# A change to a kernel

A Trainium2 kernel in raw Bass. Each change is traced through the code before it is run; then its result is given, and at the end why.

## The inputs

From the reference program:

~~~python
D_MODEL = 2048
BATCH = 1
SEQ = 128
DEPTH = 2
DEC_BATCH = 1
DEC_SEQ = 256
PAST_LEN = 128
GRID_W = 64
EXPAND = 2
E_MIX = EXPAND * D_MODEL
E_A = E_MIX // 2
E_B = E_MIX - E_A
HEAD_DIM = 128
N_HEADS_A = E_A // HEAD_DIM
NA_ROWS = 8
NA_COLS = 16
NA_QB = 16
NA_KS = NA_QB + NA_COLS
SHORT_CONV = 3
E_C = E_MIX
CONF_CONV = 31
N_EVEN = (DEPTH + 1) // 2
N_ODD = DEPTH // 2
ALPHA = (2.0 * DEPTH) ** 0.25
BETA = (8.0 * DEPTH) ** -0.25
LN_EPS = 1e-5
NEG_BIG = -1e30
kernel_name = "hybrid_natten_shortconv_conformer_dit_step"
_drawn_inputs = setup_inputs
def setup_inputs(seed: int = 0) -> dict:
    key = jax.random.key(seed)
    ks = jax.random.split(key, 24)
    f32 = jnp.float32
    nrm = lambda k, s: jax.random.normal(k, s, f32)
    return {
        "x_prompt": nrm(ks[0], (BATCH, SEQ, D_MODEL)),
        "x_sample": nrm(ks[1], (DEC_BATCH, DEC_SEQ, D_MODEL)),
        "cache_k": nrm(ks[2], (DEC_BATCH, N_EVEN, PAST_LEN, N_HEADS_A, HEAD_DIM)),
        "cache_v": nrm(ks[3], (DEC_BATCH, N_EVEN, PAST_LEN, N_HEADS_A, HEAD_DIM)),
        "c": nrm(ks[4], (DEC_BATCH, D_MODEL)),
        "c_ctx": nrm(ks[5], (D_MODEL,)),
        "w_ada": nrm(ks[6], (DEPTH, D_MODEL, 3 * D_MODEL)) * D_MODEL ** -0.5,
        "b_ada": nrm(ks[7], (DEPTH, 3 * D_MODEL)) * 0.01,
        "ln_g": 1.0 + 0.01 * nrm(ks[8], (DEPTH, D_MODEL)),
        "ln_b": 0.01 * nrm(ks[9], (DEPTH, D_MODEL)),
        "w_in_even": nrm(ks[10], (N_EVEN, D_MODEL, 4 * E_A + 4 * E_B)) * D_MODEL ** -0.5,
        "conv_short_w": nrm(ks[11], (N_EVEN, SHORT_CONV, E_B)) * SHORT_CONV ** -0.5,
        "rpb": 0.02 * nrm(ks[12], (N_EVEN, N_HEADS_A, 2 * NA_ROWS - 1, 2 * NA_COLS - 1)),
        "w_out_even": nrm(ks[13], (N_EVEN, E_MIX, D_MODEL)) * (E_MIX ** -0.5) * BETA,
        "w_in_odd": nrm(ks[14], (N_ODD, D_MODEL, 3 * E_C)) * D_MODEL ** -0.5,
        "conv_conf_w": nrm(ks[15], (N_ODD, CONF_CONV, E_C)) * CONF_CONV ** -0.5,
        "conv_conf_b": 0.01 * nrm(ks[16], (N_ODD, E_C)),
        "ln_conf_g": 1.0 + 0.01 * nrm(ks[17], (N_ODD, E_C)),
        "ln_conf_b": 0.01 * nrm(ks[18], (N_ODD, E_C)),
        "w_out_odd": nrm(ks[19], (N_ODD, E_C, D_MODEL)) * (E_C ** -0.5) * BETA,
    }
def setup_inputs(seed=0):
    import zlib
    import numpy as np
    out = dict(_drawn_inputs(seed))
    spreads = {}
    factors = {'cache_k': 4.48,
     'cache_v': 4.059,
     'b_ada': 5.251,
     'ln_g': 12.908,
     'ln_b': 12.911,
     'rpb': 200.0,
     'conv_conf_b': 23.292,
     'ln_conf_g': 200.0,
     'ln_conf_b': 200.0}
    for name, (base, spread) in spreads.items():
        noise = np.random.default_rng([zlib.crc32(name.encode()), seed]).standard_normal(out[name].shape)
        drawn = base * np.exp(spread * noise) if base else spread * noise
        out[name] = __import__('jax').numpy.asarray(drawn.astype(out[name].dtype))
    for name, factor in factors.items():
        out[name] = (out[name] * factor).astype(out[name].dtype)
    return out
~~~

## The kernel

This version passes the check below. Parts that the changes do not touch are left out, as marked.

~~~python
from contextlib import ExitStack
import concourse.bass as bass
from concourse import mybir
ALU = mybir.AluOpType
ACT = mybir.ActivationFunctionType
AX_X = mybir.AxisListType.X
F32 = mybir.dt.float32
F32R = mybir.dt.float32r
ds = bass.ds
P = 128
D = 2048
KD = D // P
TC, TL = 128, 256
T = TC + TL
E_MIX = 4096
KE = E_MIX // P
HEADS = 16
GRID_W = 64
# ... lines 19 to 22 left out
RPB_R, RPB_C = 2 * NA_ROWS - 1, 2 * NA_COLS - 1
SCALE = float(P) ** -0.5
TAPS = 31
HALO = TAPS // 2
ALPHA = 4.0 ** 0.25
LN_EPS = 1e-5
SLAB_K = 8
RING = 4
# ... lines 31 to 38 left out
class Phase:
    def __init__(self, before, bodies, order, first=0):
        self.bodies, self.order = bodies, order
# ... lines 42 to 44 left out
        self.nraw, self.nw, self.na = len(order), len(self.weights), len(self.maps)
# ... lines 46 to 59 left out
    def w(self, i, k):
        return self.w0 + k + i * self.nw
# ... lines 62 to 65 left out
    def bank(self, i, s):
        n = self.strip0 + s
        return n % RING, n // RING + 1 + i * (self.nstrips // RING)
    def low(self, i, k):
        return k % 2, self.w0 // 2 + k // 2 + i * (self.nw // 2) + 1 + RING // 2
# ... lines 71 to 75 left out
CHUNK = 4 * P
# ... lines 77 to 90 left out
EVEN = Phase(FIRST, HEADS, _order, first=1)
# ... lines 92 to 103 left out
    first = len(ODD_STRIPS)
# ... lines 105 to 107 left out
RAMP = [(k, t) for t in range(6) for k in range(3)] + [(0, 6), (0, 7)] + [(k, t) for t in (6, 7) for k in (1, 2)]
# ... lines 109 to 120 left out
ODD = Phase(OUT0, 1, _order)
ODD_STRIP = {name: s for s, name in enumerate(ODD_STRIPS)}
ODD_LAST = [ODD.weights.index((s, 1)) for s in range(ODD.nstrips)]
PAIRS_ODD = ODD.nw // 2
NORM_FROM = ODD_TAIL // 2 + 5
NORM = {NORM_FROM + n: range(4 * n, 4 * n + 4) for n in range(KE // 4)}
SPLIT = {PAIRS_ODD - 2 + n: range(4 * n, 4 * n + 4) for n in range(KE // 4)}
def odd_ready(n):
    return [(s, name) for s, name in enumerate(ODD_STRIPS) if ODD_LAST[s] in (2 * n - 2, 2 * n - 1)]
OUT1 = Phase(ODD, 4, OUT_SLABS)
EVEN_SECTIONS = [2, 1, 0, 3, 5, 6, 4, 7]
V_, K_, Q_, GA_, CG_, XIN_, BG_, GB_ = range(8)
ADDED = {}
# ... lines 134 to 146 stand in the diff
    def enter(self, i, per):
        self.base += self.k
        self.i, self.per, self.k = i, per, 0
    def leave(self, bodies):
        assert self.k == self.per, (self.k, self.per)
        self.base += self.per * bodies
# ... lines 153 to 156 left out
def program(nc, xT, w_ada, w_in_even, w_out_even, w_in_odd, w_out_odd, params, conf_w, rpb,
            cache_k, cache_v, mask, ident, yT, new_k, new_v):
    ctx = ExitStack()
    with ctx:
        sb = lambda name, shape, dt=F32: nc.alloc_sbuf_tensor(name, [P] + shape, dt)
        sem = lambda name: ctx.enter_context(nc.semaphore(name))
# ... lines 163 to 169 left out
        h_hi = placed("h_hi", [KD, T], F32R, at)
        h_lo = placed("h_lo", [KD, T], F32R, at + KD * T * 4)
        o_hi = placed("o_hi", [KE, T], F32R, at)
        at, _ = arena("mixed", KE * T * 4)
        o = placed("o", [KE, T], F32, at)
        o_lo = placed("o_lo", [KE, T], F32R, at)
        maps = [placed(f"map{m}", [2, CHUNK], F32, at + m * 8 * CHUNK) for m in range(MAP_RING)]
        raw = [sb(f"raw{s}", [SLAB_K, P]) for s in range(RING)]
        raw_flat = [r[:].rearrange("p t n -> p (t n)") for r in raw]
        w_hi = [sb(f"w_hi{s}", [SLAB_K, P], F32R) for s in range(RING)]
        w_lo = [sb(f"w_lo{s}", [SLAB_K, P], F32R) for s in range(RING)]
        par = sb("par", [N_PARAMS])
        cond = sb("cond", [KD, 32])
        mod = sb("mod", [6, KD, 2])
        mod_next = sb("mod_next", [2, KD, 2])
        eyes = sb("eye", [P + 2])
        eye, pick = eyes[:, 0:P], eyes[:, P:P + 2]
        ones = sb("ones", [P])
        at, _ = arena("blocks", 4 * T * 4)
        full = [placed(f"full{e}", [T], F32, at + e * T * 4) for e in range(2)]
        pivot = placed("pivot", [T], F32, at + 2 * T * 4)
        energy = placed("energy", [T], F32, at + 3 * T * 4)
        at, _ = arena("sums", 4 * T * 4)
# ... lines 193 to 198 stand in the diff
        def scratch(name, shape):
            nonlocal at
            n = 4
            for k in shape:
                n *= k
            t = placed(name, shape, F32, at)
# ... lines 205 to 220 left out
        PADW = T + 3 * HALO
# ... lines 222 to 228 left out
        bank = [nc.alloc_psum_tensor(f"bank{b}", [P, 512], F32) for b in range(8)]
        STRIP = bank[0:4]
        B_V, B_S0, B_S1, B_MISC = 4, 5, 6, 7
        acc = [bank[b][:, 0:PADW - 2 * HALO] for b in (B_V, B_MISC)]
        mean_bank, rstd_bank = bank[B_V][:, 0:T], bank[B_MISC][:, 0:T]
# ... lines 234 to 238 left out
        def par_of(name):
            a, b = PARAMS[name]
            return par[:, a:b]
        raw_landed = [sem(f"raw_landed{s}") for s in range(RING)]
        slots_found = sem("slots_found")
        map_landed = [sem(f"map_landed{m}") for m in range(MAP_RING)]
        map_used = sem("map_used")
        hi_ready = sem("hi_ready")
        lo_ready = [sem("lo_ready_even"), sem("lo_ready_odd")]
        slab_used = sem("slab_used")
        ada_used = sem("ada_used")
        bank_free = [sem(f"bank_free{s}") for s in range(RING)]
        x_landed = [sem(f"x_landed{j}") for j in range(GROUPS)]
        eye_landed, params_landed = sem("eye_landed"), sem("params_landed")
        cond_cleared = sem("cond_cleared")
        conf_w_landed = sem("conf_w_landed")
        cond_ready = sem("cond_ready")
        rows_out, turned, mod_ready = sem("rows_out"), sem("turned"), sem("mod_ready")
        gates_stored, gates_landed = [sem(f"gates_stored{e}") for e in range(2)], [sem(f"gates_landed{e}") for e in range(4)]
        consts_ready = sem("consts_ready")
        dve_step = sem("dve_step")
        full_ready, top_ready = sem("full_ready"), sem("top_ready")
        h_ready = sem("h_ready")
        part_turned, part_summed = sem("part_turned"), sem("part_summed")
        att_T, att_S, att_PT, att_O = (sem(n) for n in ("att_T", "att_S", "att_PT", "att_O"))
        vk_ready, max_ready, exp_ready, recip_ready, p_ready, pt_ready = (
            sem(n) for n in ("vk_ready", "max_ready", "exp_ready", "recip_ready", "p_ready", "pt_ready"))
# ... lines 266 to 271 stand in the diff
        pool_centered = sem("pool_centered")
        mean_done, centered, squared, square_used, scaled, x_ready = (
            sem(n) for n in ("mean_done", "centered", "squared", "square_used", "scaled", "x_ready"))
        u_ready, pivot_ready, pivot_applied, energy_ready = (
# ... lines 276 to 281 stand in the diff
            eng.wait_ge(bank_free[b], value + 1)
        def low_half(eng, ph, i, k):
            slot, _ = ph.raw(i, "w", k)
            mine = ph.w(0, k) % RING
            eng.wait_ge(hi_ready, ph.w(i, k) + 1)
            eng.tensor_tensor(w_lo[mine][:], raw[slot][:], w_hi[mine][:].bitcast(F32), ALU.subtract)\
               .then_inc(lo_ready[k % 2], 1)
        block = ctx.enter_context(nc.Block())
        @block.sync
        def _(sp):
            sp.dma_start(par[:], params).then_inc(params_landed, 16)
            sp.dma_start(eyes[:], ident).then_inc(eye_landed, 16)
            for e in range(2):
                sp.sem_inc(lo_ready[e], RING // 2)
            sp.sem_inc(ada_used, RING)
            def load(ph, i, r, src):
                slot = (ph.raw0 + r) % RING
                kind, k = ph.previous(r)
                if kind == "w":
                    odd, value = ph.low(i, k)
                    sp.wait_ge(lo_ready[odd], value)
                else:
                    sp.wait_ge(ada_used, ph.a(i, k) + 1 + RING)
                sp.sem_inc(slots_found, 1)
                sp.dma_start(raw_flat[slot][:, 0:src.shape[1]], src).then_inc(raw_landed[slot], 16)
# ... lines 307 to 316 left out
            def load_map(n):
                j, a, q = MAPS[n]
                if n >= MAP_RING:
                    sp.wait_ge(map_used, n - MAP_RING + 1)
# ... lines 321 to 328 left out
            with sp.Fori(1, EVEN.bodies) as i:
                for r in range(EVEN.nraw):
                    load_even(i, r)
            for i in range(OUT0.bodies):
                for r, (kind, s, q) in enumerate(OUT0.order):
# ... lines 334 to 336 left out
                        part_q, t = divmod(4 * i + q, 2)
                        load(OUT0, i, r, w_ada[2 * GROUPS + LATE_CHUNK, part_q][:, t * CHUNK:(t + 1) * CHUNK])
            for i in range(ODD.bodies):
                for r, (_, s, _) in enumerate(ODD.order):
                    kind, c = ODD_STRIPS[s]
                    load(ODD, i, r, slab_of(ODD, r, w_in_odd, c + "abg".index(kind) * KE))
# ... lines 343 to 350 stand in the diff
        @block.tensor
        def _(pe):
            for b in range(RING):
                pe.sem_inc(bank_free[b], 1)
            pe.sem_inc(mod_ready, 1)
            def slab(ph, i, k, hi, lo, blocks_ready=None, t0=0, t1=SLAB_K):
                s, q = ph.weights[k]
                b, value = ph.bank(i, s)
                out = STRIP[b][:, 0:T]
                slot = ph.w(0, k) % RING
                odd, ready = ph.low(i, k)
                if t0 == 0:
                    if q == 0:
                        pe.wait_ge(bank_free[b], value)
                    pe.wait_ge(lo_ready[odd], ready)
                for t in range(t0, t1):
                    kk = q * SLAB_K + t
                    last = q == ph.parts - 1 and t == SLAB_K - 1
                    if blocks_ready:
                        pe.wait_ge(blocks_ready[0], blocks_ready[1] + kk + 1)
                    pe.matmul(out, w_hi[slot][:, t, :], hi[:, kk, :], start=(kk == 0), stop=False)
                    pe.matmul(out, w_hi[slot][:, t, :], lo[:, kk, :], start=False, stop=False)
                    mm = pe.matmul(out, w_lo[slot][:, t, :], hi[:, kk, :], start=False, stop=last)
                if t1 == SLAB_K:
                    mm.then_inc(slab_used, 1)
            def map_slots(j, a, q):
# ... lines 377 to 381 left out
                for g in range(4):
                    kk, n = 2 * q + g, first + g // 2
                    mm = pe.matmul(bank[B_S1 + a][32 * g:32 * g + 32, 0:CHUNK], cond[:, kk, :],
                                   maps[n % MAP_RING][:, g % 2, :], start=(q == 0), stop=(q == PARTS - 2))
                    if g % 2:
                        mm.then_inc(map_used, 1)
            def turn_rows(j, a):
                pe.wait_ge(rows_out, 2 * j + a + 1)
                pe.wait_ge(mod_ready, j + 1)
                for b in range(4):
                    n = 2 * (4 * a + b)
                    mm = pe.matmul(bank[B_S0][:, n:n + 2], rows[:, a, b * P:(b + 1) * P], pick, start=True, stop=True)
                mm.then_inc(turned, 1)
# ... lines 395 to 419 left out
            def turn_late():
                pe.wait_ge(ada_used, OUT0.a(OUT0.bodies - 1, 3) + 1 + RING)
# ... lines 422 to 425 left out
            def even_head(i, first):
# ... lines 427 to 452 left out
                for k in range(2 * BG_, 2 * BG_ + 3):
                    slab(EVEN, i, k, h_hi, h_lo)
                pe.wait_ge(p_ready, i + 1)
                for j in range(3):
                    for qt in range(2):
                        n = 2 * j + qt
                        pe.transpose(bank[B_S0 + n // 4][:, n % 4 * P:(n % 4 + 1) * P],
                                     prob[:, qt * 3 * P + j * P:qt * 3 * P + (j + 1) * P], eye)
                pe.transpose(bank[B_S1][:, 2 * P:3 * P], prob[:, 6 * P:7 * P], eye).then_inc(att_PT, 1)
                slab(EVEN, i, 2 * BG_ + 3, h_hi, h_lo)
# ... lines 463 to 465 left out
                for j, v in enumerate((vk[:, 1, :], vk[:, 2, :], cv[:])):
                    mm = pe.matmul(bank[B_V][:, TC:T], v, probT[:, 2 * j:2 * j + 2, :].rearrange("p a b -> p (a b)"),
                                   start=(j == 0), stop=(j == 2))
                mm.then_inc(att_O, 1)
            even_head(0, True)
            with pe.Fori(1, EVEN.bodies) as i:
                even_head(i, False)
            def pivot_sum(tile):
# ... lines 474 to 491 stand in the diff
                pe.wait_ge(energy_ready, CLEARED[call] + CALLS[call])
                pe.matmul(bank[B_S0][:, 0:T], ones[:], energy[:], start=True, stop=False)
            def last_blocks(call, src, tiles, blocks, ready, count):
                for t in tiles:
                    pe.wait_ge(ready, count + t + 1)
                    mm = pe.matmul(bank[B_S1][:, 0:T], ones[:], src[:, t, :], start=False, stop=(t == blocks - 1))
                    if t == blocks - 1:
                        mm.then_inc(mean_done, 1)
                    pe.wait_ge(squared, BEFORE[call] + t + 1)
                    pe.wait_ge(square_used, BEFORE[call] + t)
                    pe.matmul(bank[B_S0][:, 0:T], ones[:], square[t % 2][:], start=False, stop=(t == blocks - 1))\
                      .then_inc(square_used, 1)
# ... lines 504 to 510 stand in the diff
                if k == 12:
                    pe.wait_ge(u_ready, 1)
                    pivot_sum(o[:, 0, :])
                if k == ODD_TAIL + 6:
                    gathered(1)
                    last_blocks(1, o, (KE - 2, KE - 1), KE, u_ready, 0)
            out_projection(OUT1, 1)
        @block.scalar
        def _(act):
# ... lines 520 to 523 left out
            def high_half(ph, i, k):
                slot, turn = ph.raw(i, "w", k)
                mine = ph.w(0, k) % RING
                act.wait_ge(raw_landed[slot], 16 * (turn + 1))
                act.wait_ge(slab_used, ph.w(i, k) + 1)
                act.activation(w_hi[mine][:], raw[slot][:], ACT.Copy).then_inc(hi_ready, 1)
# ... lines 530 to 536 left out
            for t in range(KD):
                act.wait_ge(full_ready, t + 1)
                act.activation(h_hi[:, t, :], full[t % 2][:], ACT.Copy).then_inc(top_ready, 1)
# ... lines 540 to 546 left out
            def last_gate(i):
                act.wait_ge(slab_used, EVEN.used(i, GB_))
                act.activation(sgb[:], STRIP[GB_ % RING][:, 0:T], ACT.Silu).then_inc(bank_free[GB_ % RING], 1)
            def even_head(i, first):
                def strip_out(s, to, func):
                    act.wait_ge(slab_used, EVEN.used(i, s))
                    act.activation(to, STRIP[s % RING][:, 0:T], func).then_inc(bank_free[s % RING], 1)
# ... lines 554 to 597 left out
            for k in range(4):
                act.activation(o_hi[:, k, :], o[:, k, :], ACT.Copy).then_inc(osplit_top, 1)
            last_gate(HEADS - 1)
            for k in range(4, SLAB_K):
                act.activation(o_hi[:, k, :], o[:, k, :], ACT.Copy).then_inc(osplit_top, 1)
            def out_projection(ph, layer):
                def advance(n):
                    k = n - 2
                    if SLAB_K <= k < KE:
                        if k == SLAB_K:
                            act.wait_ge(head_done, HEADS + 1)
                            act.wait_ge(slab_used, ph.w0 + RING)
                        act.activation(o_hi[:, k, :], o[:, k, :], ACT.Copy).then_inc(osplit_top, 1)
                def body(i, first, last):
                    for pair in range(8):
                        if first and layer and not pair:
                            for s, (_, c) in odd_ready(PAIRS_ODD):
                                gate_out(s, c)
                        if not (last and pair == 7):
                            split_high(ph, i, pair + 1)
                        if first and layer:
                            odd_step(PAIRS_ODD + pair)
                        elif first:
                            for n in STEPS_OF.get(pair, ()):
# ... lines 622 to 627 stand in the diff
                    body(i, i == 0, bool(layer) and i == ph.bodies - 1)
            def square_of(call, t, src, ready, count):
                act.wait_ge(ready, count + t + 1)
# ... lines 631 to 646 stand in the diff
                               bias=mod_next[:, 1, t, 1:2], scale=mod_next[:, 0, t, 1:2]).then_inc(full_ready, 1)
                act.wait_ge(full_ready, KD + t + 1)
                act.activation(h_hi[:, t, :], made[t % 3], ACT.Copy).then_inc(top_ready, 1)
                if t in (10, 11):
                    high_half(ODD, 0, t - 6)
            for e in range(2):
                act.sem_inc(gates_stored[e], 16)
            def gate_out(s, c):
                act.wait_ge(slab_used, ODD.used(0, s))
                act.wait_ge(gates_stored[c % 2], 16 * (c // 2 + 1))
                b, _ = ODD.bank(0, s)
                act.activation(sg[c % 2][:], STRIP[b][:, 0:T], ACT.Silu).then_inc(bank_free[b], 1)
                evicted(act, ODD, 0, s)
                act.dma_start(gates[c], sg[c % 2][:]).then_inc(gates_stored[c % 2], 16)
            def sigmoid_out(s, c):
                act.wait_ge(slab_used, ODD.used(0, s))
                if c >= 2:
                    evicted(act, ODD, 0, ODD_STRIP["a", c - 2])
                b, _ = ODD.bank(0, s)
                act.activation(sig[c % 2][:], STRIP[b][:, 0:T], ACT.Sigmoid).then_inc(bank_free[b], 1)
# ... lines 667 to 671 left out
            def odd_step(n):
                for k in SPLIT.get(n, ()):
                    act.wait_ge(mixed_ready, k + 1)
                    if k == 0:
                        act.wait_ge(slab_used, ODD.w(0, ODD.nw - 5) + 1 + RING)
                    if k == KD // 2:
                        act.wait_ge(slab_used, OUT1.w0 + RING)
                    act.activation(o_hi[:, k, :], o[:, k, :], ACT.Copy).then_inc(osplit_top, 1)
# ... lines 680 to 685 left out
            for n in range(PAIRS_ODD):
# ... lines 687 to 691 left out
                if n > 1:
                    split_high(ODD, 0, n + 1)
# ... lines 694 to 700 left out
                    elif kind == "b" and c > 3:
                        square_of(1, c - 2, o, u_ready, 0)
                if n == ODD_TAIL // 2 + 2:
                    square_of(1, KE - 2, o, u_ready, 0)
                if n == ODD_TAIL // 2 + 3:
                    square_of(1, KE - 1, o, u_ready, 0)
# ... lines 707 to 718 stand in the diff
        def _(dve):
            steps = Steps()
            def step(ins):
                ins.then_inc(dve_step, 1)
                dve.wait_ge(dve_step, steps.passed())
            def alternate(ins, chains=2, starts=False):
# ... lines 725 to 730 left out
            def modulate(layer, t):
                if t >= 2:
                    dve.wait_ge(h_ready, layer * KD + t - 1)
                for c, (a, b) in enumerate(((0, TC), (TC, T))):
                    ins = dve.tensor_scalar(full[t % 2][:, a:b], x[:, t, a:b],
                                            mod[:, 3 * layer + 1, t, c:c + 1], mod[:, 3 * layer, t, c:c + 1],
                                            ALU.mult, ALU.add)
                ins.then_inc(full_ready, 1)
            def input_low(layer, t):
                dve.wait_ge(top_ready, layer * KD + t + 1)
# ... lines 741 to 743 left out
                dve.tensor_tensor(h_lo[:, t, :], made[t % 3] if layer else full[t % 2][:], h_hi[:, t, :].bitcast(F32),
                                  ALU.subtract).then_inc(h_ready, 1)
# ... lines 746 to 756 left out
            dve.memset(ones[:], 1.0).then_inc(consts_ready, 1)
            dve.wait_ge(params_landed, 16)
            def row_out(j, a):
# ... lines 760 to 762 left out
                dve.tensor_copy(rows[:, a, :], bank[B_S1 + a][:, 0:CHUNK]).then_inc(rows_out, 1)
            def finish(j):
                dve.wait_ge(turned, 2 * j + 2)
                for a in range(2):
# ... lines 767 to 769 left out
                    ins = dve.scalar_tensor_tensor(mod[:, a, 4 * j:4 * j + 4, :], got, float(a), bb, ALU.add, ALU.add)
# ... lines 771 to 780 left out
            def even_head(i, first):
# ... lines 782 to 784 left out
                def map_ahead():
                    k = left.pop(0)
                    slot, turn = EVEN.raw(i, "a", k)
                    dve.wait_ge(raw_landed[slot], 16 * (turn + 1))
                    for t in range(2):
                        for c in range(2):
                            w, by = raw_flat[slot][:, t * CHUNK:(t + 1) * CHUNK], cond[:, 2 * k + t, c:c + 1]
                            to = part[:, c, :]
                            if k == t == 0:
                                ins = dve.tensor_scalar(to, w, by, None, ALU.mult)
                            else:
                                ins = dve.scalar_tensor_tensor(to, w, by, to, ALU.mult, ALU.add)
# ... lines 797 to 831 left out
                ins = dve.tensor_tensor(cx[:, 2 + TC:2 + T], STRIP[XIN_ % RING][:, TC:T], mix[:, TC:T], ALU.mult)
# ... lines 833 to 835 left out
                for tap in range(3):
                    wt = par_of("short_w")[:, ds(i + tap * KD, 1)]
                    for a, b, z in ((0, TC, 0), (TC, T, 1)):
                        src, dst = cx[:, a + z + tap:b + z + tap], mix[:, a:b]
                        if tap == 0:
                            ins = dve.tensor_scalar(dst, src, wt, None, ALU.mult)
                        else:
                            ins = dve.scalar_tensor_tensor(dst, src, wt, dst, ALU.mult, ALU.add)
# ... lines 844 to 858 left out
                ins = dve.tensor_tensor(mix, mix, STRIP[BG_ % RING][:, 0:T], ALU.mult)
# ... lines 860 to 902 left out
            def out_projection(ph, layer):
# ... lines 904 to 907 left out
                def body(i, first, last):
                    for pair in range(8):
# ... lines 910 to 920 left out
                        if i == 0 and pair == 5:
                            for t in range(4):
                                if layer:
                                    dve.wait_ge(x_ready, t + 1)
                                dve.tensor_scalar(x[:, t, :], x[:, t, :], ALPHA, None, ALU.mult).then_inc(x_scaled, 1)
                            if not layer:
                                next_modulation()
                        if i == 1 and pair == 2:
                            dve.wait_ge(pivot_ready, 2 * layer + 1)
                            step(dve.tensor_scalar(bank[B_S0][:, 0:T], bank[B_S1][:, 0:T], 1.0 / P, None, ALU.mult))
                            for t in range(4):
                                dve.wait_ge(z_added, 4 * layer + t + 1)
                                dve.tensor_tensor(x[:, t, :], x[:, t, :], bank[B_S0][:, 0:T], ALU.subtract)\
                                   .then_inc(z_ready, 1)
                        if i == 1 and pair in (3, 4, 5):
                            for t in range(4 * pair - 8, 4 * pair - 4):
                                if layer:
                                    dve.wait_ge(x_ready, t + 1)
                                dve.scalar_tensor_tensor(x[:, t, :], x[:, t, :], ALPHA, bank[B_S0][:, 0:T],
                                                         ALU.mult, ALU.subtract).then_inc(x_scaled, 1)
                        for s in {6: (0, 1), 7: (2, 3)}.get(pair, ()):
# ... lines 942 to 944 left out
                            for c, (a, b) in reversed(tuple(enumerate(((0, TC), (TC, T))))):
                                g = mod[:, 3 * layer + 2, t, c:c + 1]
                                ins = dve.scalar_tensor_tensor(x[:, t, a:b], STRIP[s][:, a:b], g, x[:, t, a:b],
# ... lines 948 to 951 left out
                            else:
                                ins.then_inc(z_ready, 1)
                                dve.wait_ge(z_ready, KD * layer + t + 1)
                            dve.sem_inc(bank_free[s], 1)
# ... lines 956 to 959 left out
            def late_product(i, m):
                slot, turn = OUT0.raw(i, "a", m)
                dve.wait_ge(raw_landed[slot], 16 * (turn + 1))
                for c in range(2):
                    w, by, to = raw_flat[slot][:, 0:CHUNK], cond[:, 4 * i + m, c:c + 1], part_late[:, c, :]
                    if i == m == 0:
                        ins = dve.tensor_scalar(to, w, by, None, ALU.mult)
                    else:
                        ins = dve.scalar_tensor_tensor(to, w, by, to, ALU.mult, ALU.add)
                ins.then_inc(ada_used, 1)
                dve.wait_ge(ada_used, OUT0.a(i, m) + 1 + RING)
            def sum_late():
                dve.wait_ge(part_turned, LATE_CHUNK + 1)
                for h, b in enumerate((B_V, B_MISC)):
                    at0 = LATE_CHUNK * 8 + 4 * KD + 4 * h
                    ins = dve.tensor_reduce(mod_flat[:, at0:at0 + 4],
                                            bank[b][:, 0:4 * P].rearrange("p (a b) -> p a b", a=4), AX_X, ALU.add)
                step(ins)
                ada_bias((5, 6))
            def next_modulation():
                g, b = (par_of(n)[:, 0:KD].rearrange("p (t c) -> p t c", c=1).to_broadcast([P, KD, 2])
                        for n in ("ln_g", "ln_b"))
                step(dve.tensor_tensor(mod_next[:, 0, :, :], mod[:, 4, :, :], g, ALU.mult))
# ... lines 983 to 989 stand in the diff
                if mean is not None:
                    step(dve.tensor_copy(mean, pivot[:]))
# ... lines 992 to 1012 stand in the diff
                    dve.tensor_scalar(made[t % 3][:, 0:TC], x[:, t, 0:TC], mod_next[:, 0, t, 0:1],
                                      mod_next[:, 1, t, 0:1], ALU.mult, ALU.add).then_inc(context_ready, 1)
                    if t >= 2:
                        input_low(1, t - 2)
                    if t == 12:
                        odd, ready = ODD.low(0, 2)
                        dve.wait_ge(lo_ready[odd], ready)
                        low_half(dve, ODD, 0, 4)
# ... lines 1021 to 1042 stand in the diff
                step(dve.memset(acc[e], 0.0))
            dve.wait_ge(conf_w_landed, 16)
            def conv_tap(e, c, tap):
                src = up[e][:, tap:tap + PADW - 2 * HALO]
                wt = cw[:, ds(c, 1), tap:tap + 1].rearrange("p a b -> p (a b)")
                a = acc[tap % 2]
                if tap == 0:
                    ins = dve.tensor_scalar(a, src, wt, par_of("conf_b")[:, ds(c, 1)], ALU.mult, ALU.add)
                elif tap == 1:
                    for a0, b0, z in ((0, TC, 0), (TC, T, HALO)):
                        ins = dve.scalar_tensor_tensor(a[:, a0 + z:b0 + z], src[:, a0 + z:b0 + z], wt, pivot[:, a0:b0],
                                                       ALU.mult, ALU.subtract)
                elif tap < TAPS - 1:
                    ins = dve.scalar_tensor_tensor(a, src, wt, a, ALU.mult, ALU.add)
# ... lines 1057 to 1059 left out
                to = o[:, ds(c, 1), :].rearrange("p a b -> p (a b)")
                for a0, b0, z in ((0, TC, 0), (TC, T, HALO)):
                    ins = dve.scalar_tensor_tensor(to[:, a0:b0], src[:, a0 + z:b0 + z], wt, a[:, a0 + z:b0 + z],
                                                   ALU.mult, ALU.add)
                step(ins)
                for a0, b0, z in ((0, TC, 0), (TC, T, HALO)):
                    ins = dve.tensor_tensor(to[:, a0:b0], to[:, a0:b0], acc[1][:, a0 + z:b0 + z], ALU.add)
                ins.then_inc(u_ready, 1)
                dve.wait_ge(u_ready, c + 1)
            def product(c):
                s = ODD_STRIP["a", c]
                dve.wait_ge(slab_used, ODD.used(0, s))
# ... lines 1072 to 1075 left out
                dve.tensor_tensor(u[:, 2 * HALO + TC:2 * HALO + T], STRIP[b][:, TC:T], sig[c % 2][:, TC:T], ALU.mult)\
                   .then_inc(bank_free[b], 1)
                evicted(dve, ODD, 0, s)
            product(0)
            for c in range(KE):
                for tap in range(TAPS):
                    conv_tap(c % 2, c, tap)
                if c == 1:
                    dve.wait_ge(pivot_ready, 2)
                    step(dve.tensor_scalar(pivot[:], bank[B_S1][:, 0:T], 1.0 / P, None, ALU.mult))
                    for t in range(2):
                        ins = dve.tensor_tensor(o[:, t, :], o[:, t, :], pivot[:], ALU.subtract)
                    ins.then_inc(pivot_applied, 1)
                if c < KE - 1:
                    product(c + 1)
            moments(1, E_MIX, mean_bank)
            dve.wait_ge(rstd_ready, 2)
            odd, ready = ODD.low(0, 2 * NORM_FROM)
            dve.wait_ge(lo_ready[odd], ready)
            for n in range(NORM_FROM, PAIRS_ODD):
# ... lines 1096 to 1102 stand in the diff
            pool.memset(cond[:], 0.0).then_inc(cond_cleared, 1)
            pool.sem_inc(kt_free, 1)
            def skew_of(first, last, dr0, dr1):
                at = first * RPB_R * RPB_C + (dr0 + NA_ROWS - ROWS) * RPB_C + NA_COLS - GRID_W
                src = bass.AP(rpb.tensor, at, [[RPB_R * RPB_C, last - first], [RPB_C, dr1 - dr0], [0, GRID_W],
                                               [1, SKEW_W - 1]])
                pool.dma_start(skew[first:last, dr0:dr1, :, 0:SKEW_W - 1], src).then_inc(skewed, 16)
            pool.wait_ge(h_ready, KD // 4)
# ... lines 1111 to 1114 left out
            def bias_of(i):
# ... lines 1116 to 1123 left out
                pool.tensor_tensor(bias[:], bias[:], msk[:], ALU.add).then_inc(bias_ready, 1)
# ... lines 1125 to 1133 left out
            pool.wait_ge(h_ready, KD)
# ... lines 1135 to 1143 left out
            def add_with_square(call, t, src, ready, count):
                pool.wait_ge(ready, count + t + 1)
                pool.wait_ge(total_ready, CLEARED[call] + t)
                pool.tensor_tensor(total[:], total[:], src[:, t, :], ALU.add).then_inc(total_ready, 1)
                pool.wait_ge(squared, BEFORE[call] + t + 1)
                pool.wait_ge(energy_ready, CLEARED[call] + t)
                pool.tensor_tensor(energy[:], energy[:], square[t % 2][:], ALU.add).then_inc(energy_ready, 1)
                pool.wait_ge(energy_ready, CLEARED[call] + t + 1)
# ... lines 1152 to 1158 stand in the diff
            def odd_step(n):
                for k in NORM.get(n, ()):
                    pool.wait_ge(gates_landed[k % 4], 16 * (k // 4 + 1))
                    pool.wait_ge(us_ready, k + 1)
                    pool.tensor_tensor(o[:, k, :], o[:, k, :], lg[k % 4][:], ALU.mult).then_inc(mixed_ready, 1)
            def out_projection(ph, layer):
                def body(i, first, last):
                    for pair in range(8):
                        ends = i == ph.bodies - 1 and pair == 7
# ... lines 1168 to 1171 left out
                        for t in ADDED.get((i, pair), ()):
                            if t < POOLED:
                                add_with_square(2 * layer, t, x, z_ready, KD * layer)
                        if ends and not last:
# ... lines 1176 to 1183 left out
            odd, ready = ODD.low(0, 0)
            pool.wait_ge(lo_ready[odd], ready)
            low_half(pool, ODD, 0, 2)
            pool.wait_ge(mean_known, 1)
            for t in range(2, KD):
                pool.tensor_tensor(x[:, t, :], x[:, t, :], pivot[:], ALU.subtract).then_inc(pool_centered, 1)
# ... lines 1190 to 1193 left out
            odd, ready = ODD.low(0, 4)
            pool.wait_ge(lo_ready[odd], ready)
# ... lines 1196 to 1208 left out
            pool.wait_ge(mean_known, 3)
            for t in CENTERED_BY_POOL:
                if t == POOLED:
                    pool.wait_ge(squared, BEFORE[2] + KD)
                pool.tensor_tensor(x[:, t, :], x[:, t, :], pivot[:], ALU.subtract).then_inc(pool_centered, 1)
# ... lines 1214 to 1223 left out
def kernel(**inputs):
# ... lines 1225 to 1238 left out
    cond = np.stack([a["c_ctx"], a["c"][0]], axis=0)
# ... lines 1240 to 1265 left out
~~~

## The check

Each version is built for the chip and then run in the instruction-level simulator with its race detector on. The run must end, and the outputs must be finite and agree with the reference within bounds. A version can fail by a data race, a semaphore race, a deadlock, NaN or inf, wrong values, a read of memory that it has not written, or a refusal by the build. The simulator fills memory that was never written with NaN and refuses most reads of bytes that still belong to an earlier tile.

## Change 1, to the kernel above

~~~diff
--- before.py
+++ after.py
@@ -134,13 +134,15 @@
 for _t in range(KD):
     _body, _pair = (1, 3 + _t) if _t < 4 else (_t // 4 + 1, 1 + _t % 4) if _t < KD - 4 else (3, 6 + (_t > KD - 4))
     ADDED.setdefault((_body, _pair), []).append(_t)
-POOLED = KD - 2
+POOLED = KD - 1
 CALLS = (POOLED, KE - 2, POOLED)
 BEFORE = (0, KD, KD + KE)
 CLEARED = (1, 2 + POOLED, 3 + POOLED + KE - 2)
 CENTERED_BY_DVE = (0, 2, 4, 6, 8, 10)
 CENTERED_BY_POOL = tuple(t for t in range(KD) if t not in CENTERED_BY_DVE)
-LAST_ORDER = (0, 1, 2, 3, 4, 5, 6, 7, 8, 9, 10, 11, 12, 13, 14, 15)
+CENTERED_EARLY = (0,)
+AFFINE_BY_DVE = (6, 11, 15)
+AFFINE_BY_ACT = tuple(t for t in range(KD) if t not in AFFINE_BY_DVE)
 class Steps:
     def __init__(self):
         self.base, self.k, self.i, self.per = 0, 0, 0, 0
@@ -193,6 +195,7 @@
         total = placed("total", [T], F32, at)
         rstd = placed("rstd", [T], F32, at + T * 4)
         square = [placed(f"square{e}", [T], F32, at + (2 + e) * T * 4) for e in range(2)]
+        mean_col, square_col, var_col, rstd_col = (rstd[:, 4 * n:4 * n + 3] for n in range(4))
         part = placed("part", [2, CHUNK], F32, at)
         at, _ = arena("mixer_scratch", SCRATCH)
         base = at
@@ -266,6 +269,7 @@
         head_done = sem("head_done")
         skewed, bias_landed, cache_landed, bias_ready = (
             sem(n) for n in ("skewed", "bias_landed", "cache_landed", "bias_ready"))
+        affine_done = sem("affine_done")
         kv_stored, kt_free, y_stored = sem("kv_stored"), sem("kt_free"), sem("y_stored")
         osplit_top, osplit_ready = sem("osplit_top"), sem("osplit_ready")
         z_added, z_ready, x_scaled, total_ready = (sem(n) for n in ("z_added", "z_ready", "x_scaled", "total_ready"))
@@ -276,6 +280,8 @@
             sem(n) for n in ("u_ready", "pivot_ready", "pivot_applied", "energy_ready"))
         mean_taken, mean_known, context_ready = sem("mean_taken"), sem("mean_known"), sem("context_ready")
         inv_var_ready, rstd_ready = sem("inv_var_ready"), sem("rstd_ready")
+        sums_ready, mean_col_ready, mean_spread, rstd_spread = (
+            sem(n) for n in ("sums_ready", "mean_col_ready", "mean_spread", "rstd_spread"))
         un_ready, us_ready, mixed_ready = (sem(n) for n in ("un_ready", "us_ready", "mixed_ready"))
         def evicted(eng, ph, i, s):
             b, value = ph.bank(i, s)
@@ -343,8 +349,11 @@
             with sp.Fori(0, OUT1.bodies) as i:
                 for r, (_, s, _) in enumerate(OUT1.order):
                     load(OUT1, i, r, slab_of(OUT1, r, w_out_odd, i * 4 + s))
-            for n, t in enumerate(LAST_ORDER):
-                sp.wait_ge(x_ready, KD + n + 1)
+            for t in range(KD):
+                if t in AFFINE_BY_DVE:
+                    sp.wait_ge(affine_done, AFFINE_BY_DVE.index(t) + 1)
+                else:
+                    sp.wait_ge(x_ready, KD + AFFINE_BY_ACT.index(t) + 1)
                 sp.dma_start(yT[:, t, :], x[:, t, :]).then_inc(y_stored, 16)
             sp.wait_ge(y_stored, 16 * KD)
             sp.wait_ge(kv_stored, 32 * HEADS)
@@ -474,18 +483,37 @@
                 pe.matmul(bank[B_S1][:, 0:T], ones[:], tile, start=True, stop=True).then_inc(pivot_ready, 1)
             def out_projection(ph, layer):
                 for i in range(ph.bodies):
-                    for k in range(ph.nw if i < ph.bodies - 1 else ph.nw - 1):
+                    for k in range(ph.nw):
                         slab(ph, i, k, o_hi, o_lo, (osplit_ready, KE * layer) if i == 0 and k % 4 == 0 else None)
                         if i == 1 and k == 2:
                             pe.wait_ge(z_added, 4 * layer + 1)
                             pivot_sum(x[:, 0, :])
                         if not layer and i == ph.bodies - 1 and k == 11:
                             turn_late()
-                slab(ph, ph.bodies - 1, ph.nw - 1, o_hi, o_lo, None, 0, SLAB_K // 2)
-                gathered(2 * layer)
-                last_blocks(2 * layer, x, (KD - 2,), KD, z_ready, KD * layer)
-                slab(ph, ph.bodies - 1, ph.nw - 1, o_hi, o_lo, None, SLAB_K // 2, SLAB_K)
-                last_blocks(2 * layer, x, (KD - 1,), KD, z_ready, KD * layer)
+                token_moments(2 * layer, x, KD * layer)
+            def token_columns(b, src, first, last):
+                for n in range(T // P):
+                    mm = pe.matmul(bank[b][:, T + n:T + n + 1], src[:, n * P:(n + 1) * P], ones[:, 0:1],
+                                   start=(first and n == 0), stop=(last and n == T // P - 1))
+                return mm
+            def spread(b, column):
+                for n in range(T // P):
+                    ins = pe.transpose(bank[b][:, n * P:(n + 1) * P], column[:, n:n + 1].to_broadcast([P, P]), eye)
+                return ins
+            def token_moments(call, src, count):
+                pe.wait_ge(total_ready, CLEARED[call] + CALLS[call])
+                token_columns(B_S1, total, True, False)
+                pe.wait_ge(energy_ready, CLEARED[call] + CALLS[call])
+                token_columns(B_S0, energy, True, False)
+                pe.wait_ge(z_ready, count + KD)
+                token_columns(B_S1, src[:, KD - 1, :], False, True).then_inc(sums_ready, 1)
+                pe.wait_ge(squared, BEFORE[call] + KD)
+                pe.wait_ge(square_used, BEFORE[call] + KD - 1)
+                token_columns(B_S0, square[(KD - 1) % 2], False, True).then_inc(square_used, 1)
+                pe.wait_ge(mean_col_ready, call // 2 + 1)
+                spread(B_S1, mean_col).then_inc(mean_spread, 1)
+                pe.wait_ge(rstd_ready, call + 1)
+                spread(B_S0, rstd_col).then_inc(rstd_spread, 1)
             def gathered(call):
                 pe.wait_ge(total_ready, CLEARED[call] + CALLS[call])
                 pe.matmul(bank[B_S1][:, 0:T], ones[:], total[:], start=True, stop=False)
@@ -504,7 +532,22 @@
             out_projection(OUT0, 0)
             def ahead(k, t):
                 slab(ODD, 0, k, h_hi, h_lo, (h_ready, KD) if k in (0, 3) else None, t, t + 1)
-            for k, t in RAMP:
+            HIGH_FIRST = 3
+            for t in range(HIGH_FIRST):
+                pe.wait_ge(top_ready, KD + t + 1)
+                for k in range(3):
+                    if not t:
+                        odd, ready = ODD.low(0, k)
+                        pe.wait_ge(bank_free[ODD.bank(0, k)[0]], ODD.bank(0, k)[1])
+                        pe.wait_ge(lo_ready[odd], ready)
+                    slot, out = ODD.w(0, k) % RING, STRIP[ODD.bank(0, k)[0]][:, 0:T]
+                    pe.matmul(out, w_hi[slot][:, t, :], h_hi[:, t, :], start=(t == 0), stop=False)
+                    pe.matmul(out, w_lo[slot][:, t, :], h_hi[:, t, :], start=False, stop=False)
+                pe.wait_ge(h_ready, KD + t + 1)
+                for k in range(3):
+                    slot, out = ODD.w(0, k) % RING, STRIP[ODD.bank(0, k)[0]][:, 0:T]
+                    pe.matmul(out, w_hi[slot][:, t, :], h_lo[:, t, :], start=False, stop=False)
+            for k, t in RAMP[3 * HIGH_FIRST:]:
                 ahead(k, t)
             for k in range(6, ODD.nw):
                 slab(ODD, 0, k, h_hi, h_lo)
@@ -622,6 +665,8 @@
                                 advance(n)
                         for t in ADDED.get((i, pair), ()):
                             square_of(2 * layer, t, x, z_ready, KD * layer)
+                            if t == KD - 2:
+                                act.activation(rstd[:, T - 1:T], ones[:, 0:1], ACT.Sqrt)
                 for n in () if layer else STEPS_OF[-1]:
                     advance(n)
                 for i in range(ph.bodies):
@@ -631,16 +676,15 @@
                 if BEFORE[call] + t >= 2:
                     act.wait_ge(square_used, BEFORE[call] + t - 1)
                 act.activation(square[t % 2][:], src[:, t, :], ACT.Square).then_inc(squared, 1)
-            def root(call, to):
+            def root(call, to, inverse):
                 act.wait_ge(inv_var_ready, call + 1)
-                act.activation(to, rstd[:], ACT.Sqrt).then_inc(rstd_ready, 1)
+                act.activation(to, inverse, ACT.Sqrt).then_inc(rstd_ready, 1)
             def affine(layer, t):
                 g, b = (par_of(n)[:, layer * KD + t:layer * KD + t + 1] for n in ("ln_g", "ln_b"))
                 act.activation(x[:, t, :], x[:, t, :], ACT.Identity, bias=b, scale=g).then_inc(x_ready, 1)
             out_projection(OUT0, 0)
+            root(0, rstd_col, var_col)
             split_high(ODD, 0, 1)
-            act.activation(cond[:, 0, 0:1], ones[:, 0:1], ACT.Sqrt)
-            root(0, bank[B_S0][:, 0:T])
             for t in range(KD):
                 act.wait_ge(context_ready, t + 1)
                 act.activation(made[t % 3][:, TC:T], x[:, t, TC:T], ACT.Identity,
@@ -707,12 +751,11 @@
                 if n == NORM_FROM - 1:
                     for k in range(4):
                         gate_in(k)
-                    root(1, rstd_bank)
+                    root(1, rstd_bank, rstd[:])
                 odd_step(n)
             out_projection(OUT1, 1)
-            act.activation(cond[:, 0, 0:1], ones[:, 0:1], ACT.Sqrt)
-            root(2, bank[B_S0][:, 0:T])
-            for t in LAST_ORDER:
+            root(2, rstd_col, var_col)
+            for t in AFFINE_BY_ACT:
                 act.wait_ge(scaled, KD + t + 1)
                 affine(1, t)
         @block.vector
@@ -983,7 +1026,7 @@
                 step(dve.tensor_tensor(mod_next[:, 1, :, :], mod[:, 4, :, :], b, ALU.mult))
                 step(dve.tensor_tensor(mod_next[:, 1, :, :], mod_next[:, 1, :, :], mod[:, 3, :, :], ALU.add))
             def moments(call, width, mean=None):
-                dve.wait_ge(mean_done, call + 1)
+                dve.wait_ge(mean_done, 1)
                 dve.tensor_scalar(pivot[:], bank[B_S1][:, 0:T], 1.0 / width, None, ALU.mult).then_inc(mean_known, 1)
                 dve.wait_ge(mean_known, call + 1)
                 step(dve.scalar_tensor_tensor(rstd[:], bank[B_S1][:, 0:T], 1.0 / width, pivot[:], ALU.mult, ALU.mult))
@@ -992,21 +1035,34 @@
                 dve.wait_ge(square_used, BEFORE[call] + (KE if call == 1 else KD))
                 step(dve.scalar_tensor_tensor(rstd[:], bank[B_S0][:, 0:T], 1.0 / width, rstd[:], ALU.mult, ALU.subtract))
                 dve.reciprocal(rstd[:], rstd[:]).then_inc(inv_var_ready, 1)
+            def token_moments(call):
+                dve.wait_ge(sums_ready, call // 2 + 1)
+                dve.tensor_scalar(mean_col, bank[B_S1][:, T:T + 3], 1.0 / D, None, ALU.mult).then_inc(mean_col_ready, 1)
+                dve.wait_ge(mean_col_ready, call // 2 + 1)
+                step(dve.tensor_tensor(square_col, mean_col, mean_col, ALU.mult))
+                dve.wait_ge(square_used, BEFORE[call] + KD)
+                step(dve.scalar_tensor_tensor(var_col, bank[B_S0][:, T:T + 3], 1.0 / D, square_col,
+                                              ALU.mult, ALU.subtract))
+                dve.reciprocal(var_col, var_col).then_inc(inv_var_ready, 1)
+                dve.wait_ge(mean_spread, call // 2 + 1)
+            def mean_to_pool():
+                dve.tensor_copy(pivot[:], bank[B_S1][:, 0:T]).then_inc(mean_known, 1)
             def center(t):
-                dve.scalar_tensor_tensor(x[:, t, :], bank[B_S1][:, 0:T], -1.0 / D, x[:, t, :],
-                                         ALU.mult, ALU.add).then_inc(centered, 1)
+                dve.tensor_tensor(x[:, t, :], x[:, t, :], bank[B_S1][:, 0:T], ALU.subtract).then_inc(centered, 1)
             def scale(t):
                 dve.tensor_tensor(x[:, t, :], x[:, t, :], bank[B_S0][:, 0:T], ALU.mult).then_inc(scaled, 1)
             def normalise_input():
-                for t in range(2):
-                    center(t)
-                dve.wait_ge(rstd_ready, 1)
+                center(0)
+                mean_to_pool()
+                dve.wait_ge(rstd_spread, 1)
                 for t in range(KD):
                     if t < 2:
                         dve.wait_ge(centered, t + 1)
                     else:
                         dve.wait_ge(pool_centered, t - 1)
                     scale(t)
+                    if t == 0:
+                        center(1)
                     dve.wait_ge(scaled, t + 1)
                     if t >= 3:
                         dve.wait_ge(h_ready, KD + t - 2)
@@ -1021,22 +1077,29 @@
                 input_low(1, KD - 2)
                 input_low(1, KD - 1)
             def normalise_output():
-                center(0)
-                center(2)
-                dve.wait_ge(rstd_ready, 3)
+                mean_to_pool()
+                for t in CENTERED_EARLY:
+                    center(t)
+                dve.wait_ge(rstd_spread, 2)
                 for t in range(KD):
                     if t in CENTERED_BY_DVE:
                         dve.wait_ge(centered, 2 + CENTERED_BY_DVE.index(t) + 1)
                     else:
                         dve.wait_ge(pool_centered, KD - 2 + CENTERED_BY_POOL.index(t) + 1)
                     scale(t)
-                    if t + 4 in CENTERED_BY_DVE:
+                    if t + 4 in CENTERED_BY_DVE and t + 4 not in CENTERED_EARLY:
                         center(t + 4)
+                    for done in (t - 1,) if t < KD - 1 else (t - 1, t):
+                        if done in AFFINE_BY_DVE:
+                            dve.wait_ge(scaled, KD + done + 1)
+                            g, b = (par_of(n)[:, KD + done:KD + done + 1] for n in ("ln_g", "ln_b"))
+                            dve.tensor_scalar(x[:, done, :], x[:, done, :], g, b, ALU.mult, ALU.add)\
+                               .then_inc(affine_done, 1)
             out_projection(OUT0, 0)
             dve.wait_ge(kv_stored, 32 * HEADS)
             for e in range(2):
                 step(dve.memset(up[e][:], 0.0))
-            moments(0, D)
+            token_moments(0)
             normalise_input()
             step(dve.memset(pivot[:], 0.0))
             for e in range(2):
@@ -1096,7 +1159,7 @@
                 split_low(ODD, 0, n + 1)
                 odd_step(n)
             out_projection(OUT1, 1)
-            moments(2, D)
+            token_moments(2)
             normalise_output()
         @block.gpsimd
         def _(pool):
@@ -1152,7 +1215,7 @@
                 pool.sem_inc(square_used, 1)
             def clear_sums(call, width):
                 if call:
-                    pool.wait_ge(mean_done, call)
+                    pool.wait_ge(*((sums_ready, 1) if call == 1 else (mean_done, 1)))
                     pool.wait_ge(square_used, BEFORE[call])
                 pool.memset(total[:], 0.0).then_inc(total_ready, 1)
                 pool.memset(energy[:], LN_EPS * width / P).then_inc(energy_ready, 1)
~~~

### Trace

1. The diff, in order.
- Constants: `POOLED` goes from 14 to 15; `CENTERED_EARLY`, `AFFINE_BY_DVE` and `AFFINE_BY_ACT` are new; `LAST_ORDER` goes.
- Four 3-wide column views inside `rstd`; semaphores `affine_done`, `sums_ready`, `mean_col_ready`, `mean_spread`, `rstd_spread`.
- Sync: the final stores wait on `affine_done` or `x_ready`.
- TensorE: `token_moments` on banks `B_S1` and `B_S0` (columns 384 to 386, then 0 to 383) replaces `gathered` and `last_blocks` in calls 0 and 2; the odd phase starts with high-half matmuls for t = 0 to 2.
- ScalarE: a dummy Sqrt into `rstd[:, T-1:T]`; `root` takes its source; affine is done for fewer blocks.
- VectorE: `token_moments`, `mean_to_pool`, a new `center`, reordered `normalise_input` and `normalise_output`, and some affines.
- GpSimd: `clear_sums` waits `sums_ready` for call 1 and `mean_done` 1 for call 2.

2. Sum counts. `CALLS` = (15, 30, 15) and `CLEARED` = (1, 17, 48). `total_ready` runs clear 1, plus 15 = 16, clear 17, plus 30 = 47, clear 48, plus 15 = 63. The TensorE waits are 16, 47 and 63, so they agree. Block 14 lies in `ADDED[(3, 7)]` and passes `t < POOLED`; block 15 stays with TensorE. `square_used` reaches 15 through GpSimd and 16 through the TensorE increment, and the TensorE wait is `BEFORE[call] + 15`. This closes.

3. Column matmuls. Does a `start` clear live bits? For `B_S1` the first matmul with n = 0 writes column 384 with `start`; columns 385 and 386 find their bits clear and overwrite. The second set, `first=False`, adds to all three. The Trainium skill's PSUM page says `first_mm` clears the whole bank's bits in the written quadrants and leaves data alone, so a single start per bank is sound. The stationary operand is [128, 128] and the moving one is `ones[:, 0:1]`, giving per-token sums on partitions. Column 386 is inside the 512 columns of the bank.

4. Bank sharing. VectorE reads `bank[B_S1][:, T:T+3]` after `sums_ready`, which follows the last `B_S1` column. `spread(B_S1, mean_col)` waits `mean_col_ready`, incremented by that very reader. VectorE reads `B_S0` after `square_used` 16; `spread(B_S0)` waits `rstd_ready`, which comes after `inv_var_ready`, which comes after the read. VectorE waits `mean_spread` before `mean_to_pool` and `center`, and `rstd_spread` before `scale`. A transpose of a broadcast column gives out[i, j] = column[j], the wanted spread. Bank conflicts are closed.

5. Columns in `rstd`. `mean_col` is 0:3, `square_col` 4:7, `var_col` 8:11, `rstd_col` 12:15, all disjoint. `step` orders square and variance. The ScalarE dummy writes column 383, which no column view covers; in call 2 it follows ScalarE's own `root(1)`, and that waited on VectorE's last full write. `moments(1)` rewrites the tile after the call 0 chain. Closed.

6. `clear_sums`. For call 1, does `sums_ready` 1 cover the reads of `total` and `energy`? It is on the last `B_S1` matmul, issued after the `energy` matmuls, and the skill's TensorE page states that matmuls complete in program order. For call 2, `mean_done` gets its one increment in call 1, matching `moments`' wait of 1. Closed.

7. High-first ramp. `RAMP[9:]` starts at t = 3, since the first nine entries are t = 0 to 2 with k = 0 to 2. The high products wait `top_ready` 17, 18, 19, the low ones `h_ready` 17, 18, 19. Starts occur only at t = 0, one per strip. `slab_used` increments remain with t = 7. The weights table is left out, so the strip of each k rests on the call's own use.

8. `normalise_input`. `center(0)` takes `centered` to 1. The t = 0 trip waits 1, scales, then `center(1)` makes 2. The t = 1 trip waits 2. Blocks 2 and up use `pool_centered`, 14 in all, and GpSimd starts after `mean_known` 1. `centered` stands at 2 after layer 0.

9. `mean_known` is 1 in call 0, 2 in `moments(1)` (its wait is `call + 1` = 2) and 3 in call 2, where GpSimd waits 3. Closed.

10. `normalise_output`: who centres each VectorE block? `CENTERED_BY_DVE` is still (0, 2, 4, 6, 8, 10). The early loop is `for t in CENTERED_EARLY`, so only block 0: `centered` = 3. The removed lines were `center(0)` and `center(2)`. In the loop, `center(t + 4)` runs for t + 4 in the tuple, hence t + 4 is never below 4. It gives blocks 4 (t = 0), 6 (t = 2), 8 (t = 4) and 10 (t = 6). Can block 2 come from GpSimd? `CENTERED_BY_POOL` is every t outside the VectorE tuple, so it excludes 2. No printed line centres block 2.

11. Values by hand, wait `2 + index + 1`.
- t = 0: wait 3, have 3; `center(4)` makes 4.
- t = 2: wait 4, met by block 4's increment; block 2 is scaled uncentred; `center(6)` makes 5.
- t = 4: wait 5, met; `center(8)` makes 6.
- t = 6: wait 6, met; `center(10)` makes 7.
- t = 8: wait 7, met; 12 is not in the tuple, so nothing is added.
- t = 10: index 5, wait 8. The count is 7 and the only incrementer is `center` on this same queue. VectorE stops for ever.

12. Consequences. ScalarE waits `scaled` for block 10 and never gets it; the stores wait `x_ready` and `affine_done`. Block 2 would be wrong too, but the run cannot end to be compared. Over-strict waits at t = 4 to 8 create no race.

13. Affine on VectorE: block 6 is done at trip 7, and 11 and 15 later, with `scaled` waits of 23, 28 and 32. These indices agree, and ScalarE never touches those blocks.

14. Weighing: the missing `center(2)` leaves `centered` one short at t = 10 on every schedule. No certain race or build refusal was found before it. The broadcast column as a transpose input is the least certain operand. The forecast is a hang in the last normalisation.

Verdict before the run: it deadlocks (chance of passing: 3 in 100).

### Result

The version deadlocked.

~~~text
DeadlockException: Deadlock detected!
simulate(): machine quiescent with 17 timeline(s) still parked — deadlock:
  core 0 I-13067: parked on SemWait { wait: SyncWait { sync_type: semaphore, id: 182, ant_name: Some("scaled"), wait_mode: sem_ge_imm, wait_value: Some(27), wait_reg: None }, receive_overhead_ns: 8 }
  core 0 I-1470: parked on SemWait { wait: SyncWait { sync_type: semaphore, id: 183, ant_name: Some("x_ready"), wait_mode: sem_ge_imm, wait_value: Some(26), wait_reg: None }, receive_overhead_ns: 0 }
  core 0 I-16885: parked on SemWait { wait: SyncWait { sync_type: semaphore, id: 179, ant_name: Some("centered"), wait_mode: sem_ge_imm, wait_value: Some(8), wait_reg: None }, receive_overhead_ns: 7 }
[cut]
~~~

## Trying a fix

Steps 10 and 11 found it: `I-16885` parks on `centered` at 8, block 10's wait, while the count stays at 7; `scaled` 27 and `x_ready` 26 starve behind it. This repair centres block 2 early, so it joins `CENTERED_EARLY`; the rest of the message is cut.

~~~diff
--- before.py
+++ after.py
@@ -141,5 +141,5 @@
 CENTERED_BY_DVE = (0, 2, 4, 6, 8, 10)
 CENTERED_BY_POOL = tuple(t for t in range(KD) if t not in CENTERED_BY_DVE)
-CENTERED_EARLY = (0,)
+CENTERED_EARLY = (0, 2)
 AFFINE_BY_DVE = (6, 11, 15)
 AFFINE_BY_ACT = tuple(t for t in range(KD) if t not in AFFINE_BY_DVE)
~~~

The early loop now takes `centered` to 4, and trips 0, 2, 4 and 6 take it to 8, which meets block 10's wait. Block 2 is centred before its scale. The first wait of 3 now sees an extra increment from the same queue, as it did before the change. No new space or semaphore is used. The remaining risk is a fault behind the hang, such as wrong values from the spread columns. Chance of passing: 90 in 100.

The patched version passed the check.

The run confirms that an early `center(2)` ends the hang and that the outputs agree with the reference within bounds; the patched version was not run on a chip. The patch cures the fault: block 2 is now centred before it is scaled, and no order beyond what the waits need is added. What it gives up is the start with one early block instead of two. No other printed place needs mending. The early call is one repair and not the only one that the printed code allows: with the printed waits, block 2 needs a `center(2)` on VectorE after `center(0)` and before trip 0 issues `center(4)`, or a place outside `CENTERED_BY_DVE`, so that GpSimd centres it.

## Why change 1 failed

The rule that decides the case comes from the code: for each block that a trip waits on by its index in `CENTERED_BY_DVE`, some `center` call must supply one increment of `centered`. Before the change the pair `center(0)` and `center(2)` supplied the two blocks that `center(t + 4)` cannot reach.

A chip would hang too, since the Trainium skill's page on debugging hangs names unsatisfiable semaphore waits as a cause; not run.

The trace in hindsight. The forecast of a deadlock was right, and steps 10 and 11 decided it. The parked waits bear out steps 11 and 12. Step 7 rested partly on the left-out weights table, and step 14 held the broadcast column as a doubtful transpose input; the patched version keeps both that operand and the high-first ramp, so the check accepts them, while the chip was not run. Step 12's second fault, a wrong block 2, sits in the failing version only, because the patched version centres block 2 early.

To carry over. When the work that is issued ahead of a loop changes, list which blocks that work and the loop's own look-ahead (here `t + 4`) cover together, and compare that list with the one whose index sets the semaphore waits.
